# A change to a kernel

A Trainium2 kernel in raw Bass. Each change is traced through the code before it is run; then its result is given, and at the end why.

## The inputs

From the reference program:

~~~python
D_MODEL = 1024
BATCH = 1
SEQ = 256
DEPTH = 1
CHUNK = 64
EPS = 1e-6
ROPE_THETA = 10000.0
A_HEADS = 8
A_DK = 64
A_DV = 64
CONV_K = 4
B_HEADS = 8
B_KV_HEADS = 2
B_HD = 64
IDX_HEADS = 8
IDX_HD = 64
TOPK_MAX = 256
N_GROUPS = 4
EXPERTS_PER_GROUP = 4
N_EXPERTS = N_GROUPS * EXPERTS_PER_GROUP
TOPK_IN_GROUP = 2
D_EXPERT = 256
A_QK_W = A_HEADS * A_DK
A_V_W = A_HEADS * A_DV
B_Q_W = B_HEADS * B_HD
B_KV_W = B_KV_HEADS * B_HD
CONV_W = 2 * A_QK_W + A_V_W
IN_SPLITS = (
    ("a_q", A_QK_W), ("a_k", A_QK_W), ("a_v", A_V_W), ("a_z", A_V_W),
    ("a_beta", A_HEADS), ("a_alpha", A_HEADS),
    ("b_q", B_Q_W), ("b_k", B_KV_W), ("b_v", B_KV_W),
    ("i_q", IDX_HEADS * IDX_HD), ("i_k", IDX_HD), ("i_w", IDX_HEADS),
    ("gate_a", D_MODEL), ("gate_b", D_MODEL),
)
D_IN = sum(n for _, n in IN_SPLITS)
PLE_DIM = 256
HG_HEADS = 4
HG_DK = 128
HG_DV = 128
HG_KW = HG_HEADS * HG_DK
HG_VW = HG_HEADS * HG_DV
HG_CHUNK = 64
FOX_HEADS = 8
FOX_DH = 64
FOX_BLOCK = 128
def setup_inputs(seed=0):
    out = dict(first_inputs(seed))
    for name, value in second_inputs(seed + 1).items():
        if name != "x":
            out[name + "_2"] = value
    return out
def setup_inputs(seed=0):
    import zlib
    import numpy as np
    out = dict(_drawn_inputs(seed))
    spreads = {}
    factors = {'b_gate': 7.952,
     'a_norm_g': 3.815,
     'norm2_g': 2.89,
     'b_router_expert': 4.98,
     'norm_mix_g_2': 5.257,
     'hg_lb_logits_2': 8.0,
     'hg_onorm_g_2': 8.0,
     'fox_q_norm_g_2': 8.0,
     'fox_k_norm_g_2': 8.0,
     'norm_ffn_g_2': 15.409,
     'norm_ple_g_2': 200.0,
     'w_ple_gate_2': 23.808,
     'p_2': 8.0,
     'w_ple_proj_2': 8.0}
    for name, (base, spread) in spreads.items():
        noise = np.random.default_rng([zlib.crc32(name.encode()), seed]).standard_normal(out[name].shape)
        drawn = base * np.exp(spread * noise) if base else spread * noise
        out[name] = jnp.asarray(drawn.astype(out[name].dtype))
    for name, factor in factors.items():
        out[name] = (out[name] * factor).astype(out[name].dtype)
    return out
~~~

## The kernel

This version passes the check below. Parts that the changes do not touch are left out, as marked.

~~~python
from contextlib import ExitStack
import concourse.bass as bass
from concourse import mybir
F32 = mybir.dt.float32
F32R = mybir.dt.float32r
BF16 = mybir.dt.bfloat16
I32 = mybir.dt.int32
ALU = mybir.AluOpType
ACT = mybir.ActivationFunctionType
X = mybir.AxisListType.X
P = 128
S = 256
NT = S // P
DM = 1024
KD = DM // P
# ... lines 16 to 21 left out
Z_Z, Z_BETA, Z_ALPHA, Z_BQ, Z_BV, Z_IQ, Z_IW, TOK_W = 0, 512, 520, 528, 1168, 1296, 1872, 1880
GATE0 = TOK0 + TOK_W
TOK_BLK = 470
N_TOK_BLK = TOK_W // TOK_BLK
# ... lines 26 to 30 left out
N_EXP = N_GROUPS * PER_GROUP
# ... lines 32 to 46 left out
R_N1, R_N2, R_NMIX, R_NFFN, R_NPLE, R_BG, R_CONV, R_LB, R_FIN, R_ALL = 0, 8, 16, 24, 32, 40, 56, 104, 112, 120
C_FIN, C_ALOG, C_DT, C_ANORM, C_RB, C_ONORM, C_FB, C_QN, C_KN, C_ALL = (
    0, 1024, 1032, 1040, 1104, 1124, 1252, 1260, 1324, 1388)
def two_block_program(nc, x, positions, norm1_g, w_in, b_gate, conv_w, a_log, dt_bias, a_norm_g,
# ... lines 51 to 57 left out
    with ctx:
# ... lines 59 to 71 left out
        CONV = [add(rows_by(wi, slice(256 * c, 256 * c + 256))) for c in range(6)]
        TOK = [[add(half_rows(wi, k, slice(TOK0 + TOK_BLK * b, TOK0 + TOK_BLK * (b + 1))))
                for k in range(2)] for b in range(N_TOK_BLK)]
        GATE = [add(rows_by(wi, slice(GATE0 + 256 * c, GATE0 + 256 * c + 256))) for c in range(8)]
        PROJ = [[add(rows_by(w[0], slice(512 * c, 512 * c + 512))) for c in range(2)]
                for w in (w_proj_a, w_proj_b)]
        def by_half(w):
            by_k = [[add(half_rows(w, k, slice(512 * c, 512 * c + 512))) for c in range(2)] for k in range(2)]
# ... lines 80 to 90 left out
        EXP[0][0] = add(first_rows(0, 0), (KD // 2, D_EXP))
        FIRST = EXP[0][0]
        add(first_rows(0, 1), (KD // 2, D_EXP))
        EXP[0][1] = add(expert(w_exp_up, 0, "(p k) n -> p k n"), (KD, D_EXP))
        for s in range(1, N_EXP):
            EXP[s][0] = add(expert(w_exp_gate, s, "(p k) n -> p k n"), (KD, D_EXP))
            EXP[s][1] = add(expert(w_exp_up, s, "(p k) n -> p k n"), (KD, D_EXP))
            down_chunk(s - 1)
        down_chunk(N_EXP - 1)
        HGQF = [add(rows_by(wi2, slice(256 * c, 256 * c + 256))) for c in range(4)]
        TOK2 = [[add(half_rows(wi2, k, slice(TOK0_2 + 512 * b, TOK0_2 + 512 * (b + 1))))
                 for k in range(2)] for b in range(5)]
        GATE2 = [add(rows_by(wi2, slice(GATE0_2 + 256 * c, GATE0_2 + 256 * c + 256)))
                 for c in range(8)]
        PROJ2 = [[None, None] for _ in range(2)]
        for c in range(2):
            for j, w in enumerate((w_branch_a_2, w_branch_b_2)):
                PROJ2[j][c] = add(rows_by(w[0], slice(512 * c, 512 * c + 512)))
        OUT2 = by_half(w_out_2[0])
        FFN = [[None] * 3 for _ in range(FF_PAIRS)]
        for e in range(FF_PAIRS + 1):
            if e < FF_PAIRS:
                FFN[e][0] = add(rows_by(w_ffn_gate_2[0], slice(256 * e, 256 * e + 256)))
                FFN[e][1] = add(rows_by(w_ffn_up_2[0], slice(256 * e, 256 * e + 256)))
# ... lines 115 to 117 left out
        PLEP = add(rows_by(w_ple_proj_2[0], slice(0, DM)))
        PLEG = [[add(half_rows(w_ple_gate_2[0], k, slice(512 * c, 512 * c + 512)))
                 for k in range(2)] for c in range(2)]
        N_CH = len(chunks)
        LVL2 = [TOK2[1 + n // 2][n % 2] for n in range(8)]
# ... lines 123 to 126 left out
        h_hi = sb("h_hi", [P, KD, S], F32R)
        h_lo = sb("h_lo", [P, KD, S], F32R)
        o_hi = sb("o_hi", [P, 8, S], F32R)
        o_lo = sb("o_lo", [P, 8, S], F32R)
        rt_hi = sb("rt_hi", [P, KD, 28], F32R)
        rt_lo = sb("rt_lo", [P, KD, 28], F32R)
        rt_raw = sb("rt_raw", [P, KD, 28])
        ident = sb("ident", [P, P])
        upto = sb("upto", [P, P])
        after = sb("after", [P, P])
        ones = sb("ones", [P, P])
# ... lines 138 to 141 left out
        chan = sb("chan", [P, R_ALL])
# ... lines 143 to 148 left out
        gain_p = sb("gain_p", [P, KD])
# ... lines 150 to 153 left out
        ps = ctx.enter_context(nc.psum_tensor("ps", [P, 8 * 512], F32))
        def bank(b, n=1):
            return ps[:, 512 * b:512 * (b + n)]
        def view(off, *shape, of=arena):
            n = 1
            for s in shape:
                n *= s
            v = of[:, off:off + n]
            if len(shape) == 2:
                v = v.rearrange("p (a b) -> p a b", a=shape[0])
            if len(shape) == 3:
                v = v.rearrange("p (a b c) -> p a b c", a=shape[0], b=shape[1])
            if len(shape) == 4:
                v = v.rearrange("p (a b c d) -> p a b c d", a=shape[0], b=shape[1], c=shape[2])
            return v
        def by_row(x):
            return x.rearrange("p t (j k) -> p t k j", k=KD)
        def mid(ap, n):
            return ap.unsqueeze(1).broadcast_to([ap.shape[0], n, ap.shape[1]])
        def last(ap, n):
            return ap.unsqueeze(len(ap.shape)).broadcast_to(list(ap.shape) + [n])
        def split3(ap, a):
            return ap.rearrange("p (a b) -> p a b", a=a)
# ... lines 177 to 183 left out
        z_t = view(3760, 12, S + 3)
        y_t = view(6868, 12, S)
        qkv = view(9940, NT, CONV_W)
        q_t, k_t, kb_t = ([view(first + 512 * n, 2, S) for first in (14036, 19924)] for n in range(3))
        v_b, k_b, kb_g, k_dec = (view(first, NT, 512) for first in (3760, 4784, 5808, 7892))
        gate = view(6868, 16, S)
# ... lines 190 to 196 left out
        upto_c, after_c, ident_c = (view(18132 + 64 * n, CHUNK) for n in range(3))
        lvl_c = view(18324, len(C_LEVELS), CHUNK)
        sq = view(14036, NT, DM)
        o_sq = view(5808, NT, 512)
        rt1, rt2 = view(19924, 10, 32), view(20244, 10, 32)
        k_dup, ik_dup = view(18132, NT, 2, 2, HD), view(18644, NT, 2, HD)
        ro_t = view(15060, 11, S)
        score, work = view(3760, NT, S), view(4272, NT, S)
        prob = view(10964, NT, HEADS, S)
        rel = view(10964, NT, HEADS, S)
        prob_t = view(15060, 24, P)
# ... lines 208 to 213 stand in the diff
        count = view(20500, S)
        act_s = view(4096, 2, 2, S)
        act_p = view(5120, 2, 2, S)
        xg = view(8600, NT, DM)
        cols_t = view(20000, S)
        root_rep, root_diag = view(20700, S), view(20956, NT, P)
        z2 = view(0, NT, TOK_W2)
        hq, hk, hb, hd, he = (view(5136 + 1024 * n, 8, P) for n in range(5))
        hx = view(10256, 2, 8, P)
        hsc = view(12304, 8, P)
        hqb, hkd, hkd_t, hs0 = (view(10256 + 512 * n, 4, P) for n in range(4))
        ho, hsq = view(9232, NT, 512), view(8208, NT, 512)
        fsq = view(13328, 1024)
        gate2 = view(14352, 16, S)
        qk2_t = view(5136, 8, S)
        f_mask = view(7184, NT, HEADS, P)
        prob2 = view(9232, NT, HEADS, S)
# ... lines 231 to 237 left out
        primed = small[:, 510:511]
        ssq, rms, rstd = small[:, 0:2], small[:, 2:4], small[:, 4:6]
# ... lines 240 to 266 left out
        gain_mix = small[:, 456:464]
# ... lines 268 to 276 left out
        s_rt_hi, s_rt_lo = sem("router_high"), sem("router_split")
        s_sq, s_ms, s_rt_n, s_xn, s_xt, s_hhi, s_h = (sem(n) for n in (
# ... lines 279 to 308 left out
        TURN_BANK = {1: (0, 1, 2, 3), 2: (4, 5, 6, 7), 3: (0, 1, 2, 3), 4: (0, 1, 2, 3)}
        (s_gate, s_merge, s_merge_hi, s_merged,
         s_small_ps, s_rlm, s_rle, s_comb, s_silu, s_prod2,
# ... lines 312 to 329 left out
        s_cols_ps, s_cols = sem("small_columns_in_psum"), sem("small_columns_in_sbuf")
# ... lines 331 to 336 left out
        def at_chunk(c):
            return c // 2, slice(CHUNK * (c % 2), CHUNK * (c % 2) + CHUNK)
        def by_keys(j):
            if j < 2:
                return 0, slice(j, 8, 2)
            h0 = (j - 2) % 2 + 4 * ((j - 2) // 2)
            return 1, slice(h0, h0 + 3, 2)
# ... lines 344 to 350 left out
        def _(sp):
# ... lines 352 to 354 left out
            for r, v in ((R_N1, norm1_g), (R_N2, norm2_g), (R_NMIX, norm_mix_g_2),
# ... lines 356 to 364 left out
            for i, (src, kt, n) in enumerate(chunks):
# ... lines 366 to 373 left out
                if i == RAW:
                    sp.dma_start(rt_raw[:, :, 0:4], w_router_group[0].rearrange("(k p) n -> p k n", p=P)).then_inc(s_rt, 16)
                    sp.dma_start(rt_raw[:, :, 4:20], w_router_expert[0].rearrange("(k p) n -> p k n", p=P)).then_inc(s_rt, 16)
                    sp.dma_start(rt_raw[:, :, 20:28],
# ... lines 378 to 390 left out
            for c in range(2):
                for t in range(NT):
                    cols = slice(512 * c, 512 * c + 512)
# ... lines 394 to 397 left out
        def _(pool):
# ... lines 399 to 406 left out
            pool.memset(ones[:, :], 1.0).then_inc(s_const, 1)
            pool.wait_ge(s_const, 2)
            pool.tensor_copy(ident_bf[:, :], ident[:, :]).then_inc(s_const, 1)
            pool.affine_select(out=upto[:, :], in_=ones[:, :], compare_op=ALU.is_ge, fill=0.0,
                               base=0, pattern=[[1, P]], channel_multiplier=-1).then_inc(s_const, 1)
            pool.affine_select(out=after[:, :], in_=ones[:, :], compare_op=ALU.is_gt, fill=0.0,
# ... lines 413 to 449 left out
        def _(act):
# ... lines 451 to 465 left out
            def high(turn, gains, bs=range(4)):
                for b in bs:
                    act.wait_ge(s_xt, 4 * turn + b + 1)
                    for k in (2 * b, 2 * b + 1):
                        src = bank(TURN_BANK[turn][b] if turn else b)
                        act.activation(h_hi[:, k, :], split3(src, 2)[:, k % 2, :], ACT.Copy,
                                       scale=gains[:, k:k + 1]).then_inc(s_hhi, 1)
            def first_norm():
                act.wait_ge(s_const, 2)
                act.activation(primed, ones[:, 0:1], ACT.Sqrt)
# ... lines 476 to 479 left out
                act.wait_ge(s_ms, 1)
                act.activation(rms, rms, ACT.Sqrt).then_inc(s_rt_n, 1)
                ahead(-2)
                act.wait_ge(s_chan, 1)
                high(0, chan[:, R_N1:R_N1 + 8])
            def squares(turn, c):
                cols = slice(512 * c, 512 * c + 512)
                act.wait_ge(s_x_half, 2 * (turn - 1) + c + 1)
                for t in range(NT):
                    act.activation(junk[:, t, cols], x_tok[:, t, cols], ACT.Square,
                                   accum_out=ssq4[:, c, t:t + 1]).then_inc(s_sq, 1)
            def norm(n, turn, row, between=lambda: None):
                act.activation(primed, ones[:, 0:1], ACT.Sqrt)
                gains = chan[:, row:row + 8]
                high(turn, gains, (0, 1))
                squares(turn, 0)
                high(turn, gains, (2, 3))
                between()
                squares(turn, 1)
# ... lines 499 to 510 stand in the diff
                    for t in range(NT):
                        act.activation(junk2[:, t, cols], xg[:, t, cols], ACT.Square,
                                       accum_out=ssg4[:, c, t:t + 1]).then_inc(s_sq, 1)
                act.wait_ge(s_ms, 4)
                act.activation(rms4, rms4, ACT.Sqrt).then_inc(s_rt_n, 2)
            with nc.allow_non_contiguous_dma("256 positions, one word each"):
                act.dma_start(pos_i[:, :], positions[0].rearrange("(t p) -> p t", p=P)).then_inc(s_pos, 16)
            first_norm()
            ahead(0)
            def conv_silu(c):
                act.wait_ge(s_conv, c + 1)
# ... lines 522 to 529 left out
            for c in range(6):
# ... lines 531 to 534 left out
                act.activation(z_t[:, 2 * c:2 * c + 2, 3:S + 3], split3(bank(c % 4), 2),
# ... lines 536 to 540 left out
            act.activation(rt_hi[:, :, :], rt_raw[:, :, :], ACT.Copy).then_inc(s_rt_hi, 1)
# ... lines 542 to 557 left out
            def gate_bias(tile):
                return chan[:, R_BG + tile:R_BG + tile + 1]
# ... lines 560 to 577 left out
            act.activation(nrm, nrm, ACT.Sqrt).then_inc(s_l2r, 1)
# ... lines 579 to 590 left out
            for n, b in enumerate((3, 2)):
                for odd in range(2):
                    half = slice(64 * odd, 64 * odd + 64)
# ... lines 594 to 652 left out
            act.activation(nrm[:, :, 0:8], nrm[:, :, 0:8], ACT.Sqrt).then_inc(s_orr, 1)
# ... lines 654 to 708 left out
            def gathered_high(k):
                act.wait_ge(s_sp_ps, PS_GATHER + k)
                act.activation(xs_hi[:, k, :], bank((4 + k) % 8)[:, 0:S], ACT.Copy,
# ... lines 712 to 733 left out
            def sparse_experts():
# ... lines 735 to 749 left out
                    if s:
                        ahead(EXP[s - 1][2])
                    if s == 2 * PER_GROUP + 1:
                        act.wait_ge(w_used, EXP[2 * PER_GROUP - 1][2] + 1)
                        for c in range(2):
                            slots_out_high(0, c)
                act_high_of(N_EXP - 1)
                act.wait_ge(s_sp_ps, PS_LAST_DOWN)
                slots_out_high(1, 0)
                act.wait_ge(w_used, EXP[N_EXP - 1][2] + 1)
                slots_out_high(1, 1)
# ... lines 761 to 767 stand in the diff
            routing()
            sparse_experts()
            final_and_mix()
            for c in range(4):
                ahead(HGQF[min(c + 1, 3)])
# ... lines 773 to 779 stand in the diff
            act.wait_ge(s_fg, 1)
            act.activation(hd, hk, ACT.Ln).then_inc(s_logf, 1)
            def tok_out(b):
                act.wait_ge(w_used, TOK2[b][1] + 1)
                act.activation(z2[:, 0, 512 * b:512 * b + 512], bank(4 + 2 * (b % 2)), ACT.Copy,
                               scale=rstd4[:, 2:3])
                act.activation(z2[:, 1, 512 * b:512 * b + 512], bank(5 + 2 * (b % 2)), ACT.Copy,
                               scale=rstd4[:, 3:4]).then_inc(s_tok_ev, 1)
            act.wait_ge(s_rrep, 1)
            act.wait_ge(s_small_ps, 2)
            for t in range(NT):
                act.activation(z2[:, t, Z2_F:Z2_F + 8], bank(6)[:, 8 * t:8 * t + 8], ACT.Copy,
                               scale=rstd4[:, 2 + t:3 + t]).then_inc(s_ff, 1)
            ahead(TOK2[0][1])
# ... lines 794 to 809 left out
            act.activation(nrm2, nrm2, ACT.Sqrt).then_inc(s_l2r, 1)
# ... lines 811 to 817 left out
            act.activation(nrm[:, :, 0:4], nrm[:, :, 0:4], ACT.Sqrt).then_inc(s_orr, 1)
# ... lines 819 to 843 left out
            norm(4, 3, R_NFFN)
# ... lines 845 to 848 left out
            norm(5, 4, R_NPLE, lambda: ahead(PLEP))
# ... lines 850 to 861 left out
        def _(pe):
# ... lines 863 to 866 left out
            def weights_still(i, outs, a_hi, a_lo, turn=None, ks=None, first=0, last=True):
                hi, lo = chunk(i)
                kt = chunks[i][1]
                whole = ks is None
                ks = range(kt) if whole else ks
                for c, o in enumerate(outs):
                    cols = slice(P * (first + c), P * (first + c) + P)
                    for k in ks:
                        if turn is not None and c == 0:
                            wait_h(turn, k)
# ... lines 877 to 881 left out
                if last and ks[-1] == kt - 1:
                    last_mm.then_inc(w_used, 1)
            def weights_move(i, outs, a_hi, a_lo, first, end, turn=None, k0=0, sig=None):
                hi, lo = chunk(i)
                kt, n = chunks[i][1:]
                for (t, c), o in outs.items():
                    tok = slice(P * t, P * t + P)
                    cols = slice(512 * c, min(n, 512 * c + 512))
                    for k in range(kt):
                        if turn is not None and t == 0:
                            wait_h(turn, k0 + k)
# ... lines 893 to 897 left out
            def turn_x(turn, meanwhile=lambda: None):
                for t in range(NT):
                    pe.wait_ge(s_xn, 2 * turn + t + 1)
                    for b in range(4):
# ... lines 902 to 904 left out
                        if t == NT - 1:
                            m.then_inc(s_xt, 1)
                meanwhile()
            def turn_half(turn, c):
                pe.wait_ge(s_x_half, 2 * (turn - 1) + c + 1)
                for b in (2 * c, 2 * c + 1):
                    for k in (2 * b, 2 * b + 1):
                        for t in range(NT):
                            m = pe.transpose(split3(bank(TURN_BANK[turn][b]), 2)[:, k % 2, P * t:P * t + P],
                                             x_tok[:, t, P * k:P * k + P], ident[:, :])
                    m.then_inc(s_xt, 1)
            def root_rows(b, count):
                pe.wait_ge(s_diag, count)
                for t in range(NT):
# ... lines 919 to 925 stand in the diff
            def repeat_rows():
                pe.wait_ge(s_const, 2)
                pe.wait_ge(s_rep, 176)
                for r in range(3):
                    n = min(512, C_ALL - 512 * r)
                    m = pe.matmul(bank(4 + r)[:, 0:n], ones[0:1, :], rep_row[0:1, 512 * r:512 * r + n],
                                  start=True, stop=True)
                m.then_inc(s_chan_ps, 1)
                pe.matmul(bank(6)[:, 400:432], ones[0:1, :], freq_row[0:1, :], start=True,
                          stop=True).then_inc(s_chan_ps, 1)
            turn_x(0)
# ... lines 937 to 943 left out
            def tok_block(T, b, width, base, between=lambda: None):
                if base + b >= 2:
                    pe.wait_ge(s_tok_ev, base + b - 1)
                outs = {(t, 0): bank(4 + 2 * (b % 2) + t)[:, 0:width] for t in range(NT)}
                weights_move(T[b][0], outs, h_hi, h_lo, True, False)
                between()
                weights_move(T[b][1], outs, h_hi[:, 4:8], h_lo[:, 4:8], False, True)
            def project(PR, n, c, j, qs=range(4)):
                outs = [split3(bank(PROJ_BANK[n][c][j] + q // 2), 2)[:, q % 2, :] for q in qs]
                weights_still(PR[j][c], outs, o_hi[:, 4 * j:4 * j + 4], o_lo[:, 4 * j:4 * j + 4], first=qs[0],
                              last=qs[-1] == 3)
# ... lines 955 to 973 left out
            def gate_chunk(G, c, ev, ks=None):
# ... lines 975 to 977 left out
                weights_still(G[c], [b[:, 0, :], b[:, 1, :]], h_hi, h_lo, None, ks)
# ... lines 979 to 988 left out
            tok_block(TOK, 0, TOK_BLK, 0)
# ... lines 990 to 996 left out
            tok_block(TOK, 2, TOK_BLK, 0)
# ... lines 998 to 1005 left out
            for c in (1, 2):
                t, rows_c = at_chunk(c)
                m = pe.matmul(bank(4 - c)[:, 64:72], ones[rows_c, :], glog[rows_c, t, :], start=True, stop=True)
            m.then_inc(s_gsum, 1)
            tok_block(TOK, 3, TOK_BLK, 0)
# ... lines 1011 to 1027 left out
            pe.wait_ge(s_tok_ev, N_TOK_BLK)
# ... lines 1029 to 1172 left out
            def both_parities(left, right, sig, first_only=False):
                for j in range(0, 6, 2):
                    t = by_keys(j)[0]
                    pairs = list(zip(heads_of(j), heads_of(j + 1)))
                    for n, hs in enumerate(pairs):
                        for odd, h in enumerate(hs):
                            r = slice(64 * odd, 64 * odd + 64)
# ... lines 1180 to 1222 left out
            turn_probs(prob, 0, range(2, 6))
            prob_times_v(prob_t, lambda s, h: z_tok[:, s, Z_BV + HD * (h // 4):Z_BV + HD * (h // 4) + HD], 0)
            project(PROJ, 0, 1, 0, range(2, 4))
            mix(PROJ, OUT, 0)
            def small_cols(b, cols, ks, turn=None):
                o = bank(b)[0:cols.stop - cols.start, 256:512]
                for k in ks:
                    if turn is not None:
                        wait_h(turn, k)
                    pe.matmul(o, rt_hi[:, k, cols], h_hi[:, k, :], start=(k == 0), stop=False)
                    pe.matmul(o, rt_hi[:, k, cols], h_lo[:, k, :], start=False, stop=False)
# ... lines 1234 to 1239 stand in the diff
                    m = pe.transpose(bank(b)[:, n * t:n * t + n], cols_t[0:n, P * t:P * t + P], ident[0:n, 0:n])
                m.then_inc(sig, 1)
            def tokens_still(i, outs, ks=range(KD), ready=lambda k: None):
                hi, lo = chunk(i)
                for n, (slots, o) in enumerate(outs):
                    for k in ks:
                        if n == 0:
                            ready(k)
                        w_k = k - ks[0]
                        pe.matmul(o, xs_hi[:, k, slots], hi[:, w_k, :], start=(k == 0), stop=False)
                        pe.matmul(o, xs_hi[:, k, slots], lo[:, w_k, :], start=False, stop=False)
                        last_mm = pe.matmul(o, xs_lo[:, k, slots], hi[:, w_k, :], start=False, stop=(k == KD - 1))
# ... lines 1252 to 1254 left out
            toks = [slice(P * t, P * t + P) for t in range(NT)]
            def ranks():
                pe.wait_ge(s_group, 1)
                o = bank(2)
                pe.matmul(o[:, 0:4], upto[:, :], ga1[:, 0, :], start=True, stop=True)
                pe.matmul(o[:, 4:8], ones[:, :], ga1[:, 0, :], start=True, stop=False)
                pe.matmul(o[:, 4:8], upto[:, :], ga1[:, 1, :], start=False, stop=True)
                pe.matmul(o[:, 8:12], ones[:, :], ga1[:, 0, :], start=True, stop=False)
                pe.matmul(o[:, 8:12], ones[:, :], ga1[:, 1, :], start=False, stop=True).then_inc(s_sp_ps, 1)
            def gather(k):
                for t in range(NT):
                    m = pe.matmul(bank((4 + k) % 8)[:, 0:S], by_row(x_tok)[:, t, k, :], place[:, t, :],
# ... lines 1267 to 1277 stand in the diff
                    gather(k)
            def slot_tiles():
                pe.wait_ge(s_comb, 1)
                for w in range(2):
                    for t in range(NT):
                        m = pe.matmul(bank(0)[:, 17 * w:17 * w + 17], place[:, t, toks[w]], scal[:, t, :],
                                      start=(t == 0), stop=(t == NT - 1))
                m.then_inc(s_sp_ps, 1)
                for w in range(2):
                    for t in range(NT):
                        m = pe.transpose(split3(bank(2), 2)[:, w, toks[t]], place[:, t, toks[w]], ident[:, :])
# ... lines 1289 to 1296 left out
            def down(s, cs, sig):
# ... lines 1298 to 1302 left out
                for n, w in enumerate(WINDOWS[s // PER_GROUP]):
                    for c in cs:
                        o, cols = bank(2 * w + c), slice(512 * c, 512 * c + 512)
# ... lines 1306 to 1318 left out
            def sparse_experts():
# ... lines 1320 to 1333 left out
                last = N_EXP - 1
                pe.wait_ge(s_y, 2)
                spread(0, 0)
                turn_act(last)
                spread(1, 0)
                down(last, (0,), s_sp_ps)
                down(last, (1,), w_used)
# ... lines 1341 to 1369 left out
            routing()
            sparse_experts()
            turn_half(2, 0)
            first = [[split3(bank(c), 2)[:, j, :] for j in range(2)] for c in range(2)]
            weights_still(HGQF[0], first[0], h_hi, h_lo, 2, range(0, 4))
            turn_half(2, 1)
            weights_still(HGQF[1], first[1], h_hi, h_lo, None, range(0, 4))
            weights_still(HGQF[0], first[0], h_hi, h_lo, 2, range(4, 8))
            weights_still(HGQF[1], first[1], h_hi, h_lo, None, range(4, 8))
            for c in (2, 3):
                b = split3(bank(c), 2)
                weights_still(HGQF[c], [b[:, 0, :], b[:, 1, :]], h_hi, h_lo)
# ... lines 1382 to 1388 stand in the diff
            for n in range(len(LEVELS) + 1):
                if n:
                    pe.wait_ge(s_hx, n)
                if n >= 2:
                    pe.wait_ge(s_hsc, n - 1)
                for u in range(8):
                    b = bank(2 * (n % 2) + u // 4)[:, P * (u % 4):P * (u % 4) + P]
                    left, right = (hk[:, u, :], hq[:, u, :]) if n == 0 else (hx[:, n % 2, u, :],) * 2
                    m = pe.matmul(b, left, right, start=True, stop=True)
                m.then_inc(s_hsc_ps, 1)
                b, k = 1 + n // 2, n % 2
                if n == 0:
                    pe.wait_ge(s_ff, 2)
                elif k == 0:
                    pe.wait_ge(s_tok_ev, N_TOK_BLK + b - 1)
# ... lines 1404 to 1410 left out
            pe.wait_ge(s_tok_ev, N_TOK_BLK + 4)
# ... lines 1412 to 1428 left out
            pe.wait_ge(s_tok_ev, N_TOK_BLK + 5)
# ... lines 1430 to 1443 left out
            for j0 in both_parities(lambda h: qk2_t[:, h // 2, :], lambda h: qk2_t[:, 4 + h // 2, :], None, True):
                t = by_keys(j0)[0]
                for j in (j0, j0 + 1):
                    hs = heads_of(j)
                    for n, h in enumerate(hs):
                        o = split3(bank(j), len(hs))[:, n, :]
                        if t == 1:
                            pe.matmul(o[:, 0:P], ones[:, :], f_mask[:, 0, h, :], start=False, stop=False)
                            pe.matmul(o[:, 0:P], upto[:, :], last(glog[:, 1, h], P),
# ... lines 1453 to 1483 left out
            for c in range(2):
                outs = {(t, 0): bank(2 * c + t) for t in range(NT)}
                turn = 4 if c == 0 else None
                weights_move(PLEG[c][0], outs, h_hi, h_lo, True, False, turn)
                weights_move(PLEG[c][1], {(0, 0): bank(2 * c)}, h_hi[:, 4:8], h_lo[:, 4:8], False, True, turn, 4,
# ... lines 1489 to 1491 left out
        def _(dve):
# ... lines 1493 to 1498 left out
            def mark(ins):
                n_dve[0] += 1
                ins.then_inc(s_dve, 1)
                return n_dve[0]
            def ahead(i, end=N_CH):
                while split_at[0] < min(i + SPL, end):
                    j = split_at[0]
                    _, kt, n = chunks[j]
                    dve.wait_ge(w_high, j + 1)
                    dve.tensor_tensor(w_lo[:, j % SPL, 0:kt * n], raw[:, j % RAW, 0:kt * n],
                                      w_hi[:, j % SPL, 0:kt * n].bitcast(F32), sub).then_inc(w_ready, 1)
# ... lines 1510 to 1521 stand in the diff
                dve.wait_ge(s_chan_ps, 1)
                dve.tensor_copy(chan[:, :], bank(7)[:, 0:R_ALL]).then_inc(s_chan, 1)
                dve.wait_ge(s_rt_n, 1)
                step(dve.reciprocal(rstd, rms))
                for t in range(NT):
                    dve.tensor_scalar(xn[:, t], x_tok[:, t], rstd[:, t:t + 1], None, mult).then_inc(s_xn, 1)
                ahead(-2)
                dve.wait_ge(s_chan, 1)
                low(0, chan[:, R_N1:R_N1 + 8])
            def root_of(n, dst):
                dve.wait_ge(s_sq, sum(SQUARES[0:n + 1]))
                step(dve.tensor_tensor(ssq, ssq4[:, 0], ssq4[:, 1], add_))
                dve.tensor_scalar(rms, ssq, 1.0 / DM, EPS, mult, add_).then_inc(s_ms, 1)
                dve.wait_ge(s_rt_n, n + 1)
                step(dve.reciprocal(dst, rms))
# ... lines 1537 to 1540 left out
            def root_rows(b, count):
                dve.wait_ge(s_rrep_ps, count)
                dve.tensor_copy(root_rep, bank(b)[:, 0:S]).then_inc(s_rrep, 1)
                dve.wait_ge(s_rrep, count)
            def final_and_mix():
                def times_gain(c):
                    cols = slice(512 * c, 512 * c + 512)
# ... lines 1548 to 1550 left out
                low(2, gain_mix, (0, 1))
# ... lines 1552 to 1554 left out
                low(2, gain_mix, (2, 3))
# ... lines 1556 to 1561 left out
                dve.scalar_tensor_tensor(rms4[:, 2:4], ssg, 1.0 / DM, rms4[:, 2:4], mult, add_).then_inc(s_ms, 2)
                dve.wait_ge(s_rt_n, 4)
                step(dve.reciprocal(rstd4, rms4))
                diagonal(rstd4[:, 2:4])
                dve.wait_ge(s_xt, 12)
# ... lines 1567 to 1571 left out
            dve.tensor_tensor(gain_mix, chan[:, R_FIN:R_FIN + 8], chan[:, R_NMIX:R_NMIX + 8], mult)
            step(dve.memset(z_t[:, :, 0:3], 0.0))
            for c in range(6):
                ahead(CONV[c])
                dve.wait_ge(s_conv_ev, c + 1)
                for k in range(4):
                    for ct in (2 * c, 2 * c + 1):
                        w = chan[:, R_CONV + 12 * k + ct:R_CONV + 12 * k + ct + 1]
                        taps = z_t[:, ct, k:k + S]
# ... lines 1581 to 1592 left out
            step(dve.tensor_tensor(cs[:, 1], last(pos_f[:, :], 32), mid(over[:, 0, :], 2), mult))
            magic = 12582912.0
            step(dve.tensor_scalar(turns, cs[:, 1], 0.15915494309189535, magic, mult, add_))
            step(dve.tensor_scalar(turns, turns, magic, None, sub))
            for part in (6.28125, 0.0019350051879882812, 3.0199159819567e-07):
                step(dve.scalar_tensor_tensor(cs[:, 1], turns, -part, cs[:, 1], mult, add_))
            step(dve.tensor_scalar(cs[:, 0], cs[:, 1], 1.5707963267948966, None, add_))
            step(dve.tensor_scalar(over, cs[:, 0], 3.141592653589793, -6.283185307179586,
                                   ALU.is_gt, mult))
            step(dve.tensor_tensor(cs[:, 0], cs[:, 0], over, add_))
            dve.tensor_scalar(cs[:, :, :, :], cs[:, :, :, :], 3.1415925, -3.1415925, ALU.min,
                              ALU.max).then_inc(s_trig, 1)
            ahead(TOK[0][1])
# ... lines 1606 to 1611 stand in the diff
                dve.tensor_scalar(sp3, sp2, 1.0, None, add_).then_inc(s_spe, 1)
                dve.wait_ge(s_spm, ln_count)
                step(dve.scalar_tensor_tensor(sp1, sp1, 0.0, sp3, ALU.max, add_))
            ahead(TOK[1][0])
            dve.wait_ge(s_qkv, 6)
            step(dve.tensor_tensor(sq, qkv[:, :, 0:DM], qkv[:, :, 0:DM], mult))
            nrm_all = small[:, 128:160]
            step(dve.tensor_reduce(nrm_all, sq.rearrange("p t (h d) -> p (t h) d", d=HD), X, add_))
            dve.tensor_scalar(nrm_all, nrm_all, EPS, None, add_).then_inc(s_l2s, 1)
            ahead(TOK[1][1])
            dve.wait_ge(s_l2r, 1)
            step(dve.reciprocal(nrm_all, nrm_all))
            step(dve.tensor_scalar(nrm[:, :, 0:8], nrm[:, :, 0:8], HD ** -0.5, None, mult))
            for t in range(NT):
                heads = qkv[:, t, 0:DM].rearrange("p (h d) -> p h d", d=HD)
                m = mark(dve.tensor_tensor(heads, heads, last(nrm[:, t, :], HD), mult))
# ... lines 1628 to 1638 left out
            for t in range(NT):
                dve.tensor_tensor(h64(v_b[:, t]), h64(qkv[:, t, 1024:1536]), last(beta[:, t], HD), mult)
                m = dve.tensor_tensor(h64(k_b[:, t]), h64(qkv[:, t, 512:1024]), last(beta[:, t], HD), mult)
# ... lines 1642 to 1645 left out
            for t in range(NT):
                dve.tensor_tensor(h64(q_dec[:, t]), h64(qkv[:, t, 0:512]), last(e_g[:, t], HD), mult)
                dve.tensor_tensor(h64(k_dec[:, t]), h64(qkv[:, t, 512:1024]), last(e_gl[:, t], HD), mult)
                m = dve.tensor_tensor(h64(kb_g[:, t]), h64(k_b[:, t]), last(e_g[:, t], HD), mult)
# ... lines 1650 to 1665 left out
            for t in range(NT):
                m = dve.tensor_tensor(g_mask[:, t], mid(after_c, HEADS), last(glog[:, t], CHUNK), mult)
# ... lines 1668 to 1687 left out
            for n in range(1, len(C_LEVELS)):
# ... lines 1689 to 1698 left out
                if n == 1:
                    ahead(GATE[0])
                    dve.wait_ge(s_sin, 1)
                    dve.wait_ge(s_tok_ev, N_TOK_BLK)
# ... lines 1703 to 1705 left out
            for c in range(3):
                dve.wait_ge(s_st_ps, c + 1)
                for odd in range(2):
                    r = slice(64 * odd, 64 * odd + 64)
# ... lines 1710 to 1715 left out
                if c < 2:
                    dve.wait_ge(s_st, c + 1)
                    for odd in range(2):
                        r = slice(64 * odd, 64 * odd + 64)
                        m = mark(dve.tensor_tensor(faded[r], state[r, (c + 1) % 2, :, r],
                                                   last(fade[r, c, :], HD), mult))
                    dve.wait_ge(s_dve, m)
            def o_norm(o, o_sq, n, heads, dim, gain, z, middle):
# ... lines 1724 to 1732 left out
                for t in range(NT):
                    ot = o[:, t].rearrange("p (h d) -> p h d", d=dim)
                    m = mark(dve.tensor_tensor(ot, ot, last(nrm[:, t, 0:heads], dim), mult))
# ... lines 1736 to 1799 left out
            def softmax(prb, srcs, scale, base, meanwhile=lambda t: None):
# ... lines 1801 to 1807 left out
                for t in range(NT):
# ... lines 1809 to 1811 left out
                    dve.tensor_tensor(prb[:, t, :, 0:k], prb[:, t, :, 0:k], last(rden[:, t, 0:8], k),
                                      mult).then_inc(s_prob, 1)
            softmax(prob, lambda t: [(slice(0, 8), prob[:, t, :, 0:P * (t + 1)],
# ... lines 1815 to 1834 left out
            def mix(PR, OU, n, row, end=N_CH):
# ... lines 1836 to 1843 left out
                    dve.tensor_tensor(ga[c], ga[c], gb[n], add_).then_inc(s_merge, 1)
                    ahead(PR[1][c], end)
                    dve.wait_ge(s_merge_hi, 2 * n + c + 1)
                    dve.tensor_tensor(h_lo[:, 4 * c:4 * c + 4, :], ga[c], h_hi[:, 4 * c:4 * c + 4, :].bitcast(F32),
                                      sub).then_inc(s_merged, 1)
                ahead(OU[0][0], end)
                ahead(OU[1][0], end)
                for c in range(2):
                    dve.wait_ge(w_used, OU[c][1] + 1)
                    cols = slice(512 * c, 512 * c + 512)
                    dve.tensor_tensor(x_tok[:, :, cols], x_tok[:, :, cols], split3(bank(PROJ_BANK[n][0][c], 2), 2),
                                      add_).then_inc(s_x_half, 1)
# ... lines 1856 to 1862 stand in the diff
                                  sub).then_inc(s_p_ready, 1)
            def ffn(F, first, before_sum):
                for e in range(len(F)):
                    ahead(F[e][0])
                    dve.wait_ge(w_used, F[e][0] + 1)
                    if e >= 2:
                        dve.wait_ge(s_a, first + e - 1)
                    dve.tensor_tensor(act_s[:, e % 2], split3(bank(4 + 2 * (e % 2)), 2), mid(root_rep, 2),
                                      mult).then_inc(s_scaled, 1)
                    ahead(F[e][1])
                    dve.wait_ge(w_used, F[e][1] + 1)
                    dve.wait_ge(s_silu, first + e + 1)
# ... lines 1875 to 1884 left out
                for c in range(2):
                    cols = slice(512 * c, 512 * c + 512)
# ... lines 1887 to 1894 left out
            def gathered_low(k):
                dve.wait_ge(s_sp_act, SB_GATHER + k)
                dve.scalar_tensor_tensor(xs_lo[:, k, :], bank((4 + k) % 8)[:, 0:S], gain_p[:, k:k + 1],
# ... lines 1898 to 1903 left out
            def slots_out_low(w, c):
                dve.wait_ge(s_y_hi, 2 * w + c + 1)
                cols = slice(512 * c, 512 * c + 512)
                dve.tensor_tensor(y_lo[:, w, cols], bank(2 * w + c), y_hi[:, w, cols].bitcast(F32),
                                  sub).then_inc(s_y, 1)
            def sparse_experts():
# ... lines 1910 to 1932 left out
                for c in range(2):
                    cols = slice(512 * c, 512 * c + 512)
                    if c == 0:
                        dve.wait_ge(s_down_half, 1)
                    else:
                        dve.wait_ge(s_sp_ps, PS_SPREAD)
                    dve.tensor_tensor(x_tok[:, :, cols], x_tok[:, :, cols], split3(bank(4 + 2 * c, 2), 2),
                                      add_).then_inc(s_x_half, 1)
            for j in range(N_GROUPS):
                dve.memset(group4[:, j:j + 1], float(PER_GROUP * j))
                dve.memset(seq[:, j:j + 1], float((1, 0, 2, 3)[j]))
                m = mark(dve.memset(tie[:, j:j + 1], float(4 - j)))
# ... lines 1945 to 1953 stand in the diff
                step(dve.tensor_tensor(dst, src, last(top, 4), ALU.is_equal))
                step(dve.tensor_tensor(dst, dst, mid(tie, 2), mult))
                step(dve.tensor_reduce(gs2, dst, X, ALU.max))
                step(dve.tensor_tensor(dst, dst, last(gs2, 4), ALU.is_equal))
            dve.wait_ge(s_small_ps, 1)
            for t in range(NT):
                m = mark(dve.scalar_tensor_tensor(rl[:, t], bank(5)[:, 20 * t:20 * t + 20], r_moe[:, t:t + 1],
                                                  rep[:, C_RB:C_RB + 20], mult, add_))
            dve.wait_ge(s_dve, m)
            gl = rl[:, :, 0:4]
            one_hot(ga1, gl, gs1)
            dve.nop().then_inc(s_group, 1)
            step(dve.tensor_tensor(ttmp, rl[:, :, 4:20].rearrange("p t (g j) -> p t g j", j=4), last(ga1, 4), mult))
            step(dve.tensor_reduce(el, ttmp.rearrange("p t g j -> p t j g"), X, add_))
            dve.tensor_tensor(gl, gl, last(gs1, 4), sub).then_inc(s_rlm, 1)
            step(dve.tensor_reduce(gs3, el, X, ALU.max))
            dve.tensor_tensor(el, el, last(gs3, 4), sub).then_inc(s_rlm, 1)
# ... lines 1971 to 1973 left out
            step(dve.tensor_tensor(cmp16, mid(key4, 4), last(key4, 4), ALU.is_gt))
            step(dve.tensor_reduce(ord4, cmp16, X, add_))
            step(dve.tensor_tensor(sel16, last(seq, 4), mid(ord4, 4), ALU.is_equal))
# ... lines 1977 to 1980 left out
            step(dve.tensor_tensor(cmp16, mid(ord4, 4), last(ord4, 4), ALU.is_lt))
# ... lines 1982 to 2010 left out
            step(dve.tensor_tensor(e1h, e1h, last(gs1, 4), mult))
# ... lines 2012 to 2015 left out
            dve.tensor_tensor(scal[:, :, 0:16].rearrange("p t (i j) -> p t i j", j=4), last(tok_pos, 4),
# ... lines 2017 to 2024 left out
            l0, l1 = chan[:, R_LB:R_LB + 4], chan[:, R_LB + 4:R_LB + 8]
# ... lines 2026 to 2035 left out
            ahead(TOK2[0][0])
# ... lines 2037 to 2050 left out
            for u in range(8):
                m = mark(dve.tensor_tensor_scan(hb[:, u, :], ones[:, :], hd[:, u, :], 0.0, mult, add_))
            dve.wait_ge(s_dve, m)
            flat_b, flat_d, flat_e, flat_k, flat_q = (v.rearrange("p a b -> p (a b)") for v in (hb, hd, he, hk, hq))
            for n in range(len(LEVELS) + 1):
                if n < len(LEVELS):
# ... lines 2057 to 2061 left out
                    if n == 0:
                        ahead(TOK2[0][1])
# ... lines 2064 to 2090 left out
            dve.wait_ge(s_tok_ev, N_TOK_BLK + 4)
# ... lines 2092 to 2100 left out
            for t in range(NT):
                qk = h64(z2[:, t, Z2_Q:Z2_V])
                m = mark(dve.tensor_tensor(qk, qk, last(nrm2[:, t, :], HD), mult))
# ... lines 2104 to 2112 left out
            for t in range(NT):
                m = dve.tensor_tensor(f_mask[:, t], mid(after[:, :], 8), last(glog[:, t], P), mult)
# ... lines 2115 to 2128 left out
            low(3, chan[:, R_NFFN:R_NFFN + 8], (2, 3))
# ... lines 2130 to 2134 left out
            low(4, chan[:, R_NPLE:R_NPLE + 8], (0, 1))
            low(4, chan[:, R_NPLE:R_NPLE + 8], (2, 3))
# ... lines 2137 to 2142 left out
            for c in range(2):
                for t in range(NT):
                    cols = slice(512 * c, 512 * c + 512)
# ... lines 2146 to 2155 left out
def kernel(**inputs):
# ... lines 2157 to 2171 left out
    out = nc.dram_tensor("out", (1, S, DM), F32, kind="ExternalOutput").ap()
# ... lines 2173 to 2175 left out
~~~

## The check

Each version is built for the chip and then run in the instruction-level simulator with its race detector on. The run must end, and the outputs must be finite and agree with the reference within bounds. A version can fail by a data race, a semaphore race, a deadlock, NaN or inf, wrong values, a read of memory that it has not written, or a refusal by the build. The simulator fills memory that was never written with NaN and refuses most reads of bytes that still belong to an earlier tile.

## Change 1, to the kernel above

~~~diff
--- before.py
+++ after.py
@@ -208,6 +208,7 @@
         ga, gb = [view(18448 + 1024 * c, 4, S) for c in range(2)], (view(5808, 4, S), view(8208, 4, S))
         act_s2, act_p2 = (view(4096 + 1024 * n, 2, NT, D_EXP) for n in range(2))
         place = view(6144, NT, S)
+        x_cols = view(18448, KD, S)
         xs_hi, xs_lo = (view(8192 + 2048 * n, KD, S, of=arena_rounded) for n in range(2))
         y_hi, y_lo = (view(12288 + 2048 * n, 2, DM, of=arena_rounded) for n in range(2))
         place_t = view(16384, 2, S, of=arena_rounded)
@@ -499,12 +500,12 @@
                 act.wait_ge(s_ms, n + 1)
                 act.activation(rms, rms, ACT.Sqrt).then_inc(s_rt_n, 1)
             def final_and_mix():
+                high(2, gain_mix, (0, 1))
+                squares(2, 0)
                 act.activation(primed, ones[:, 0:1], ACT.Sqrt)
-                squares(2, 0)
-                high(2, gain_mix, (0, 1))
                 squares(2, 1)
+                high(2, gain_mix, (2, 3))
                 ahead(HGQF[0])
-                high(2, gain_mix, (2, 3))
                 for c in range(2):
                     cols = slice(512 * c, 512 * c + 512)
                     act.wait_ge(s_xg, c + 1)
@@ -761,7 +762,11 @@
                 ahead(EXP[N_EXP - 1][2])
             merge_high(PROJ, 0)
             keep(OUT, FIRST)
-            norm(1, 1, R_N2)
+            act.activation(primed, ones[:, 0:1], ACT.Sqrt)
+            for c in range(2):
+                squares(1, c)
+            act.wait_ge(s_ms, 2)
+            act.activation(rms, rms, ACT.Sqrt).then_inc(s_rt_n, 1)
             def cols_to_sbuf(b, n, count):
                 act.wait_ge(s_cols_ps, count)
                 act.activation(cols_t[0:n, :], bank(b)[0:n, 256:512], ACT.Copy).then_inc(s_cols, 1)
@@ -773,7 +778,7 @@
                 act.wait_ge(s_scaled, c + 1)
                 dst = (hq if c < 2 else hk).rearrange("p a b -> p (a b)")[:, 512 * (c % 2):512 * (c % 2) + 512]
                 act.activation(dst, dst, ACT.Silu if c < 2 else ACT.Sigmoid).then_inc(s_hev, 1)
-            cols_to_sbuf(6, 8, 2)
+            cols_to_sbuf(6, 8, 1)
             ahead(TOK2[0][0])
             act.wait_ge(s_lbs, 1)
             act.activation(small[:, 384:392], small[:, 384:392], ACT.Exp).then_inc(s_lbe, 1)
@@ -919,7 +924,7 @@
                     m = pe.matmul(bank(b)[:, P * t:P * t + P], ones[:, :], root_diag[:, t, :], start=True, stop=True)
                 m.then_inc(s_rrep_ps, 1)
             def wait_h(turn, k):
-                pe.wait_ge(s_h, 8 * turn + max(k + 1, 2))
+                pe.wait_ge(s_h, 8 * turn + max(k + 1, 2 - (turn == 2)))
             pe.wait_ge(s_const, 1)
             pe.wait_ge(s_rows, 144)
             pe.transpose(bank(7)[:, 0:R_ALL], rows[:, :], ident[0:R_ALL, 0:R_ALL]).then_inc(s_chan_ps, 1)
@@ -1234,6 +1239,14 @@
                     m = pe.matmul(o, rt_lo[:, k, cols], h_hi[:, k, :], start=False, stop=(k == KD - 1))
                 if ks[-1] == KD - 1:
                     m.then_inc(s_cols_ps, 1)
+            def router(ks):
+                for k in ks:
+                    pe.wait_ge(s_h, 8 + 2 * (k // 2) + 2)
+                    for t in range(NT):
+                        m = pe.matmul(bank(5)[:, 20 * t:20 * t + 20], x_cols[:, k, P * t:P * t + P], rt_raw[:, k, 0:20],
+                                      start=(k == 0 and t == 0), stop=(k == KD - 1 and t == NT - 1))
+                if ks[-1] == KD - 1:
+                    m.then_inc(s_small_ps, 1)
             def turn_cols(b, n, count, sig):
                 pe.wait_ge(s_cols, count)
                 for t in range(NT):
@@ -1267,11 +1280,10 @@
                                   start=(t == 0), stop=(t == NT - 1))
                 m.then_inc(s_sp_ps, 1)
             def routing():
-                pe.wait_ge(s_rt_lo, 1)
-                small_cols(5, slice(0, 20), range(0, 4), 1)
+                pe.wait_ge(s_rt_lo, 2)
+                router(range(0, 4))
                 turn_half(1, 1)
-                small_cols(5, slice(0, 20), range(4, 8), 1)
-                turn_cols(5, 20, 1, s_small_ps)
+                router(range(4, 8))
                 ranks()
                 pe.wait_ge(s_place, 1)
                 for k in range(KD):
@@ -1382,7 +1394,7 @@
                 if c == 2:
                     root_rows(7, 1)
             small_cols(6, slice(20, 28), range(KD))
-            tok_block(TOK2, 0, 512, N_TOK_BLK, lambda: turn_cols(6, 8, 2, s_small_ps))
+            tok_block(TOK2, 0, 512, N_TOK_BLK, lambda: turn_cols(6, 8, 1, s_small_ps))
             pe.wait_ge(s_rrep, 1)
             pe.wait_ge(s_hev, 4)
             pe.wait_ge(s_fg, 2)
@@ -1510,12 +1522,17 @@
                     split_at[0] += 1
             def low(turn, gains, bs=range(4)):
                 for b in bs:
-                    dve.wait_ge(s_hhi, 8 * turn + 2 * b + 2)
+                    dve.wait_ge(s_hhi, 8 * (turn - (turn > 1)) + 2 * b + 2)
                     for k in (2 * b, 2 * b + 1):
                         src = bank(TURN_BANK[turn][b] if turn else b)
                         dve.scalar_tensor_tensor(h_lo[:, k, :], split3(src, 2)[:, k % 2, :],
                                                  gains[:, k:k + 1],
                                                  h_hi[:, k, :].bitcast(F32), mult, sub).then_inc(s_h, 1)
+            def turned_columns(bs):
+                for b in bs:
+                    dve.wait_ge(s_xt, 4 + b + 1)
+                    dve.tensor_copy(x_cols[:, 2 * b:2 * b + 2, :],
+                                    split3(bank(TURN_BANK[1][b]), 2)).then_inc(s_h, 2)
             def first_norm():
                 dve.wait_ge(s_sq, 2)
                 dve.tensor_scalar(rms, ssq, 1.0 / DM, EPS, mult, add_).then_inc(s_ms, 1)
@@ -1606,6 +1623,9 @@
             dve.wait_ge(s_rt_hi, 1)
             dve.tensor_tensor(rt_lo[:, :, :], rt_raw[:, :, :], rt_hi[:, :, :].bitcast(F32),
                               sub).then_inc(s_rt_lo, 1)
+            dve.wait_ge(s_rt_lo, 1)
+            dve.tensor_tensor(rt_raw[:, :, 0:20], rt_raw[:, :, 0:20], last(chan[:, R_N2:R_N2 + 8], 20),
+                              mult).then_inc(s_rt_lo, 1)
             def softplus(n, ln_count):
                 dve.scalar_tensor_tensor(sp2, sp1, -1.0, sp1, mult, ALU.min).then_inc(s_spe, 1)
                 dve.wait_ge(s_spx, n + 1)
@@ -1856,7 +1876,10 @@
                     if c == 0:
                         ahead(OU[0][1], end)
                         ahead(OU[1][1], end)
-                        low(2 * n + 1, chan[:, row:row + 8], (0, 1))
+                        if n == 0:
+                            turned_columns((0, 1))
+                        else:
+                            low(3, chan[:, row:row + 8], (0, 1))
             def p_low():
                 dve.wait_ge(s_p_hi, 1)
                 dve.tensor_tensor(o_lo[:, 4:6, :], split3(bank(6), 2), o_hi[:, 4:6, :].bitcast(F32),
@@ -1945,9 +1968,7 @@
             step(dve.memset(count, 1.0))
             step(dve.tensor_tensor_scan(count, count, count, 0.0, mult, add_))
             mix(PROJ, OUT, 0, R_N2, FIRST)
-            low(1, chan[:, R_N2:R_N2 + 8], (2, 3))
-            dve.wait_ge(s_cols_ps, 1)
-            dve.tensor_copy(cols_t[0:20, :], bank(5)[0:20, 256:512]).then_inc(s_cols, 1)
+            turned_columns((2, 3))
             root_of(1, r_moe)
             def one_hot(dst, src, top):
                 step(dve.tensor_reduce(top, src, X, ALU.max))
~~~

### Trace

1. The hunks in order.
 - View `x_cols`: arena words 18448 to 20495.
 - ACT `final_and_mix`: `high(2, ..)`, `squares(2, ..)`, the priming Sqrt and `ahead(HGQF[0])` change order. Touches h_hi, junk, s_xt, s_hhi, s_sq.
 - ACT `norm(1, 1, R_N2)` becomes priming, two `squares`, and the root. Eight s_hhi increments go.
 - `cols_to_sbuf(6, 8, 1)`: the s_cols_ps count goes from 2 to 1.
 - `wait_h`: the floor for turn 2 falls from 2 to 1.
 - New PE `router`: bank 5, x_cols, rt_raw, s_h, s_small_ps.
 - `routing`: waits s_rt_lo at 2, and the first `small_cols` and `turn_cols` go.
 - `turn_cols(6, 8, 1, ..)`: the s_cols count is 1.
 - DVE `low`: new s_hhi thresholds.
 - DVE `turned_columns`: banks 0 to 3 into x_cols, s_h by 2.
 - DVE scales rt_raw columns 0:20 by the norm2 gain.
 - `mix` and the routing code call `turned_columns`. The copy into cols_t goes.

2. Does x_cols land on live bytes? It has 8*256 = 2048 words, so it ends before 20496. `ga` is two views of 1024 words at 18448 and 19472, exactly the same range; `count` starts at 20500. The first write is `turned_columns((0, 1))`, in the second loop of `mix`. Before it, DVE waited `s_merge_hi` for both c (ACT has read ga[0] and ga[1]) and `w_used` at OU[0][1] + 1, which needs the PE to have used the h_lo made from ga. `cols_t` at 20000 to 20255 lies inside x_cols, but its routing write is deleted. The remaining one, ACT's `cols_to_sbuf(6, 8, 1)`, waits s_cols_ps, which the PE raises after all experts, long after the router. The printed views leave no live owner. The address of `junk` is left out, so its overlap with x_cols cannot be tested.

3. s_h counts. Turn 0 gives 8. `turned_columns` gives 10, 12, 14, 16 for b = 0..3. `pe.wait_ge(s_h, 8 + 2 * (k // 2) + 2)` asks 10 at k=0, 12 at k=3, 14 at k=4 and 16 at k=7. Each value implies that pair's copy has completed. Turn 2 starts from 16 and `wait_h` uses 8*2, so the base holds; turns 3 and 4 start at 24 and 32.

4. s_hhi counts. ACT raises 8 in turn 0, none in turn 1, 8 in turn 2. `low(2, ..)` b=0 waits 8*1+2 = 10; b=3 waits 16. Turn 3 b=0 waits 18 and turn 4 b=3 waits 32. They match the highs actually issued. `turned_columns` waits s_xt at 4+b+1 = 5..8, and turn 1 still makes four increments through `turn_half`, so turn 2's 9..12 stay right.

5. Is the lower floor in `wait_h` a PSUM hazard? A floor of 2 keeps the PE off a bank that DVE still reads for k=1. In turn 2 the sources are banks 4 to 7, while `first` writes banks 0 and 1. At s_h 17, h_hi[0] and h_lo[0] are complete, since `low` follows `high`. DVE may be reading bank 4 while the PE writes bank 0. The Trainium skill's PSUM page makes the collision one of bank and quadrant, so different banks do not meet. `turn_half(2, 1)` writes banks 6 and 7. No fault.

6. Router arithmetic. x_cols[:, k, 128 tokens] as stationary and rt_raw[:, k, 0:20] as moving give [128, 20] at bank 5, columns 20t. Both are F32 in SBUF, a legal pair, as with `place` and `scal`. `start` is true only for k=0, t=0. Does t=1 accumulate on old contents? That start clears the bits of the whole bank over all four quadrants, as the Trainium skill's PSUM page states, so columns 20:40 are overwritten at k=0 and added to from k=1. A start on t=1 would have cleared t=0's bits; there is none. Between k=3 and k=4, `turn_half(1, 1)` touches only banks 2 and 3. DVE reads `bank(5)[:, 20 * t:20 * t + 20]`, the same layout, after s_small_ps 1.

7. Is bank 5 free at s_h 10? The old `small_cols(5, ..)` waited `wait_h(1, 0)`, also 10, and `low` stood exactly where `turned_columns` stands, after the c=0 x_tok add. The new write does cover three more quadrants. PROJ_BANK is left out, so whether the c=1 add reads bank 5 is not shown; such a read covers all partitions, so it would already have met the old output in quadrant 0.

8. rt_raw. ACT reads it whole for rt_hi, and DVE waits s_rt_hi. The rt_lo subtraction then raises s_rt_lo to 1, DVE waits that, and the in-place product raises it to 2. Shapes: [P, 8, 20] by chan[:, 8:16] broadcast over 20. chan was awaited in `first_norm`. PE waits s_rt_lo 2. The value is the sum of x*(g*W), then r_moe scales it: the same logits as before. `small_cols(6, slice(20, 28), ..)` uses rt_hi and rt_lo, which are untouched by the product.

9. Bank reuse after turn 1. `ranks` writes bank 2; the router has already waited s_h 14 and 16, so DVE has finished with banks 2 and 3. `gather(1)` writes bank 5 after s_place, which follows the logits. PE cannot overwrite a turned bank early.

10. ACT in turn 1. `squares(1, 0)` waits s_x_half 1, `squares(1, 1)` waits 2; four s_sq increments, as before. `s_ms` 2 comes from `root_of(1, r_moe)`. DVE reaches it after `turned_columns((2, 3))`, which needs s_xt 8 from the PE, which needs s_x_half 2 and s_h 12. No ACT step sits in that chain. The squares no longer wait s_xt, so junk may be written earlier; x_tok is already stable by s_x_half. The OUT matmuls read h_hi and h_lo, and ACT no longer writes h_hi in this turn. An overlap of junk with anything still in use would need the missing address.

11. Does `ahead(HGQF[0])` after `high(2, (2, 3))` deadlock? `high` b=2 waits s_xt 11, from `turn_half(2, 1)`, which stands after `weights_still(HGQF[0], .., range(0, 4))`. That chunk is index EXP[last][2]+1. ACT's earlier `ahead(EXP[N_EXP - 1][2])` splits up to, but not including, that index minus 1 plus SPL, so it is covered for SPL of at least 2. HGQF[1] is used by the PE only after `turn_half(2, 1)`, so the delayed ahead may supply it. DVE's `low(2, .., (0, 1))` needs only s_hhi 12, from the first highs. A DVE `ahead(HGQF[0])` placed before that low would close a cycle; lines 1548 to 1550 are left out. One placed after it is harmless, since PE then reaches `turn_half(2, 1)` regardless.

12. s_cols_ps and s_cols. Only `small_cols(6, ..)` now raises s_cols_ps, to 1; ACT waits 1 and raises s_cols to 1; `turn_cols(6, 8, 1, ..)` waits 1 and raises s_small_ps to 2, which ACT's `s_small_ps, 2` needs. Consistent.

13. Weighing. Every printed count balances, and no fault is certain on any schedule. The riskiest new access is the write of x_cols over ga, closed by `dve.wait_ge(s_merge_hi, 2 * n + c + 1)` and the w_used wait. What remains is junk's address and the place of DVE's ahead in `final_and_mix`, both unprinted. The forecast is a pass.

Verdict before the run: it passes the check (chance of passing: 80 in 100).

### Result

The version passed the check. It also gave the right result on a Trainium2 chip.

## Why change 1 passed

A near version failed with a data race:

~~~text
PsumBankConflict: PSUM bank conflict (core 0): DVE READ(ps) and the earlier Activation READ(ps) both use PSUM bank 0, partitions 0-31, and nothing orders them: the earlier instruction is Activation instruction #8 and engine DVE is only synchronized with Activation instructions through #7.
Prior Instruction I-625 : ACT Activation out=[dt.float32r@h_hi_set+256:[[2048, 128], [1, 256]]] in=[dt.float32@ps_set+256:[[4096, 128], [1, 256]], 0, dt.float32@chan_set+1:[[120, 128], [1, 1]], 0] func=ActivationFunctionType.Copy  update:S[h_high]++1
[cut]
~~~

From that version to this one:

~~~diff
--- before.py
+++ after.py
@@ -925,5 +925,5 @@
                 m.then_inc(s_rrep_ps, 1)
             def wait_h(turn, k):
-                pe.wait_ge(s_h, 8 * turn + k + 1)
+                pe.wait_ge(s_h, 8 * turn + max(k + 1, 2 - (turn == 2)))
             pe.wait_ge(s_const, 1)
             pe.wait_ge(s_rows, 144)
@@ -1523,6 +1523,6 @@
             def low(turn, gains, bs=range(4)):
                 for b in bs:
+                    dve.wait_ge(s_hhi, 8 * (turn - (turn > 1)) + 2 * b + 2)
                     for k in (2 * b, 2 * b + 1):
-                        dve.wait_ge(s_hhi, 8 * (turn - (turn > 1)) + k + 1)
                         src = bank(TURN_BANK[turn][b] if turn else b)
                         dve.scalar_tensor_tensor(h_lo[:, k, :], split3(src, 2)[:, k % 2, :],
~~~

The easiest place to break is the bank that ACT and DVE share in `low`. Each bank in `TURN_BANK` holds two k slices. ACT reads both in `high`, raising s_hhi once per k, and DVE then reads the same two. The line that keeps them apart is `dve.wait_ge(s_hhi, 8 * (turn - (turn > 1)) + 2 * b + 2)`. For turn 0 and b=0 it asks 2, so ACT has finished both slices before DVE reads either. Turn 1 now raises no s_hhi, so turn 2 asks 10, 12, 14, 16, again after each whole pair.

The near version waited inside the k loop for `... + k + 1`. At k=0 that is 1, so DVE reads the first half of bank 0 while ACT may still read the second. The message names this: the ACT Copy into `h_hi_set+256` from `ps_set+256` with gain `chan_set+1` is k=1, Activation instruction #8, and DVE is synchronized only through #7. The DVE read is the k=0 `scalar_tensor_tensor`, likely, as its id is cut.

Both instructions only read the bank, so neither changes what the other should get; the fault is not in the order of values. On the chip, though, the same page says that colliding readers mostly get wrong data. The rule is the bank rule: the message states it, and the Trainium skill's PSUM page counts two reads by different engines in one bank and quadrant as a collision, even at disjoint columns.

The trace in hindsight. The forecast was right. Step 4 decided it by its recounted thresholds, 10 and 16 for turn 2, 18 and 32 later. It matched counts only and did not ask why each wait covers a whole pair, so the ACT and DVE bank conflict went untested; step 13 ranked x_cols over ga as riskiest instead.

Step 10 is false in "No ACT step sits in that chain": `root_of` runs `dve.wait_ge(s_sq, sum(SQUARES[0:n + 1]))`, met by ACT's `squares`, before it raises s_ms. There is still no cycle, since the printed `squares` wait on s_x_half.

Steps 7, 10 and 11 rested on left-out lines: PROJ_BANK, junk's address, SPL and the place of DVE's `ahead`. The pass settles them for this version.

To carry over. When the semaphore thresholds between two engines that read the same PSUM bank are renumbered, check that each wait covers the other engine's last access to the whole bank and not only to the slice about to be read.
